# A change to a kernel

A Trainium2 kernel in Tile. Each change is traced through the code before it is run; then its result is given, and at the end why.

## The inputs

From the reference program:

~~~python
D_MODEL = 1024
BATCH = 1
SEQ = 2048
DEPTH = 1
CHUNK = 64
QBLOCK = 128
HEAD_DIM = 64
MIX_WIDTH = D_MODEL
A_HEADS = 4
A_WIDTH = A_HEADS * 2 * HEAD_DIM
B_HEADS = 8
B_WIDTH = B_HEADS * HEAD_DIM
IN_WIDTH = 6 * 512
D_FF = ((8 * D_MODEL // 3 + 255) // 256) * 256
PLE_DIM = 256
ROPE_THETA = 10000.0
LN_EPS = 1e-5
DEEPNORM_ALPHA = (2.0 * DEPTH) ** 0.25
DEEPNORM_BETA = (8.0 * DEPTH) ** -0.25
kernel_name = "hymba_diff_stickbreak_deepnorm_encoder"
_first_inputs = setup_inputs
_narrow_inputs = setup_inputs
~~~

The reference program's inputs, by name, type and shape:

~~~text
x: float32 [1, 2048, 1024]
p: float32 [1, 1, 2048, 256]
ln_emb_g: float32 [1024]
ln_emb_b: float32 [1024]
w_in: float32 [1, 1024, 3072]
lam_q1: float32 [1, 64]
lam_k1: float32 [1, 64]
lam_q2: float32 [1, 64]
lam_k2: float32 [1, 64]
subln_g: float32 [1, 128]
w_out: float32 [1, 1024, 1024]
ln1_g: float32 [1, 1024]
ln1_b: float32 [1, 1024]
w_ffn_gate: float32 [1, 1024, 2816]
w_ffn_up: float32 [1, 1024, 2816]
w_ffn_down: float32 [1, 2816, 1024]
ln2_g: float32 [1, 1024]
ln2_b: float32 [1, 1024]
w_ple_gate: float32 [1, 1024, 1024]
b_ple_gate: float32 [1, 1024]
w_ple_proj: float32 [1, 256, 1024]
ln3_g: float32 [1, 1024]
ln3_b: float32 [1, 1024]
~~~

## The kernel

This version passes the check below.

~~~python
import math
from contextlib import ExitStack
import numpy as np
import concourse.bass as bass
import concourse.tile as tile
from concourse import mybir
from concourse.masks import make_identity
F32 = mybir.dt.float32
F32R = mybir.dt.float32r
BF16 = mybir.dt.bfloat16
AF = mybir.ActivationFunctionType
ALU = mybir.AluOpType
AX = mybir.AxisListType
PSUM = bass.MemoryType.PSUM
DRAM = bass.MemoryType.DRAM
S = 2048
D = 1024
KT = D // 128
FF = 2816
NF = FF // 128
PLE = 256
TG = 512
NTG = S // TG
EPS = 1e-5
ALPHA = 2.0 ** 0.25
NEG = -1e30
LAM_INIT = 0.8 - 0.6 * math.exp(-0.3 * 0)
RS = 2.0 ** -11
def trunk(tc, ctx, a, out):
    nc = tc.nc
    vec, act, pe, pool, sync = nc.vector, nc.scalar, nc.tensor, nc.gpsimd, nc.sync
    def f(t):
        return t.bitcast(F32)
    const = ctx.enter_context(tc.tile_pool(name="const", bufs=1))
    dram = ctx.enter_context(tc.tile_pool(name="scratch", bufs=1, space=DRAM))
    h0_d = dram.tile([S, D], F32, name="h0_d")
    qA_d = dram.tile([8, 2, 64, S], F32, name="qA_d")
    kA_d = dram.tile([8, 2, 64, S], F32, name="kA_d")
    qB_d = dram.tile([8, 2, 64, S], F32, name="qB_d")
    kB_d = dram.tile([8, 2, 64, S], F32, name="kB_d")
    vA_d = dram.tile([S, 4, 2, 128], F32, name="vA_d")
    vB_d = dram.tile([S, 8, 2, 64], F32, name="vB_d")
    mix_d = dram.tile([KT, 128, S], F32, name="mix_d")
    hT_d = dram.tile([NTG, KT, 128, 2, TG], F32, name="hT_d")
    ident = const.tile([128, 128], F32, name="ident")
    make_identity(nc, ident)
    identb = const.tile([128, 128], BF16, name="identb")
    vec.tensor_copy(identb, ident)
    maskA = const.tile([128, 64], BF16, name="maskA")
    pool.memset(maskA, 0.0)
    pool.memset(maskA[0:64], NEG)
    maskB = const.tile([128, 128], BF16, name="maskB")
    pool.memset(maskB, 0.0)
    pool.affine_select(out=maskB, in_=maskB, pattern=[[-1, 128]], base=-1, channel_multiplier=1,
                       compare_op=ALU.is_ge, fill=NEG)
    mhalf = const.tile([128, 4], F32, name="mhalf")
    pool.memset(mhalf, -0.5)
    epst = const.tile([128, 1], F32, name="epst")
    pool.memset(epst, EPS)
    ones = const.tile([128, 128], F32, name="ones")
    pool.memset(ones, 1.0)
    neglam = const.tile([128, 1], F32, name="neglam")
    gs2 = const.tile([128, 1], F32, name="gs2")
    with tc.tile_pool(name="lamp", bufs=1) as lp:
        lam = lp.tile([128, 4, 64], F32, name="lam")
        for j, n in enumerate(("lam_q1", "lam_k1", "lam_q2", "lam_k2")):
            sync.dma_start(out=lam[:, j], in_=a[n].to_broadcast([128, 64]))
        pr = lp.tile([128, 2, 64], F32, name="pr")
        vec.tensor_tensor(out=pr, in0=lam[:, 0:4:2], in1=lam[:, 1:4:2], op=ALU.mult)
        sm = lp.tile([128, 2], F32, name="sm")
        vec.tensor_reduce(out=sm, in_=pr, axis=AX.X, op=ALU.add)
        ee = lp.tile([128, 2], F32, name="ee")
        act.activation(out=ee, in_=sm, func=AF.Exp)
        vec.tensor_tensor(out=neglam, in0=ee[:, 1:2], in1=ee[:, 0:1], op=ALU.subtract)
        vec.tensor_scalar(out=neglam, in0=neglam, scalar1=-LAM_INIT, scalar2=None, op0=ALU.add)
        gcol = lp.tile([128, 1], F32, name="gcol")
        sync.dma_start(out=gcol, in_=a["subln_g"])
        vec.tensor_scalar(out=gs2, in0=gcol, scalar1=(1.0 - LAM_INIT) * RS, scalar2=None, op0=ALU.mult)
    def mm3(ps, lh, ll, rh, rl, first, last):
        pe.matmul(ps, lh, rh, start=first, stop=False)
        pe.matmul(ps, lh, rl, start=False, stop=False)
        pe.matmul(ps, ll, rh, start=False, stop=last)
    def split(src, hi, lo, lo_eng=None, scale=None, early=0):
        if early:
            with tc.high_priority(early):
                return split(src, hi, lo, lo_eng, scale)
        if scale is None:
            act.activation(out=hi, in_=src, func=AF.Copy)
            (lo_eng or vec).tensor_tensor(out=lo, in0=src, in1=f(hi), op=ALU.subtract)
        else:
            act.activation(out=hi, in_=src, func=AF.Copy, scale=scale)
            (lo_eng or vec).scalar_tensor_tensor(out=lo, in0=src, scalar=scale, in1=f(hi),
                                                 op0=ALU.mult, op1=ALU.subtract)
    def load_gb(gp, *names):
        res = []
        for name in names:
            hs = []
            for i in range(2):
                t = gp.tile([128, 512], F32, name="gb", tag="gb")
                sync.dma_start(out=t, in_=a[name][:, 512 * i:512 * i + 512].to_broadcast([128, 512]))
                hs.append(t)
            res.append(hs)
        return res
    def layer_norm(sp, src, dst, g, b):
        st = sp.tile([128, 2, 6], F32, name="st", tag="st")
        for j in range(2):
            vec.bn_stats(out=st[:, j], in_=src[:, 512 * j:512 * j + 512])
        mv = sp.tile([128, 2], F32, name="mv", tag="mv")
        vec.bn_aggr(out=mv, in_=st)
        rstd = sp.tile([128, 2], F32, name="rstd", tag="rstd")
        pool.tensor_tensor(out=rstd[:, 1:2], in0=mv[:, 1:2], in1=epst, op=ALU.add)
        pool.tensor_tensor(out=rstd[:, 0:1], in0=rstd[:, 1:2], in1=mhalf[:, 0:1], op=ALU.pow)
        hs = [slice(0, 512), slice(512, 1024)]
        for j in range(2):
            vec.scalar_tensor_tensor(out=src[:, hs[j]], in0=src[:, hs[j]], scalar=mv[:, 0:1], in1=g[j],
                                     op0=ALU.subtract, op1=ALU.mult)
        for j in range(2):
            vec.scalar_tensor_tensor(out=dst[:, hs[j]], in0=src[:, hs[j]], scalar=rstd[:, 0:1], in1=b[j],
                                     op0=ALU.mult, op1=ALU.add)
    def to_T(tp, tag, hp, src_tiles, res):
        for k in range(KT):
            ps = tp.tile([128, TG], F32, name="ps", tag=tag)
            for j in range(4):
                pe.transpose(ps[:, 128 * j:128 * j + 128], src_tiles[j][:, 128 * k:128 * k + 128], ident)
            t = hp.tile([128, 2, TG], F32R, name="hT", tag="hT")
            split(ps, t[:, 0], t[:, 1])
            res.append(t)
            yield 0.44
    def load_w(wp, src, tag="w", bufs=None):
        n = src.shape[-1]
        raw = wp.tile([128, n], F32, name="raw", tag="raw", bufs=3)
        sync.dma_start(out=raw, in_=src)
        w = wp.tile([128, 2, n], F32R, name="w", tag=tag, bufs=bufs)
        split(raw, w[:, 0], w[:, 1], lo_eng=pool)
        return w
    def drain(g):
        for _ in g:
            pass
    def merge(*streams):
        drain(merged(*streams))
    def merged(*streams):
        st = [[x[0], float(x[1]), 0.0, x[2] if len(x) > 2 else 0.0] for x in streams]
        while st:
            s = min(st, key=lambda s: s[3] + (1 - s[3]) * s[2] / s[1])
            try:
                cost = next(s[0])
                s[2] += cost
                yield cost
            except StopIteration:
                st.remove(s)
    def advance(g, cost):
        for c in g:
            cost -= c
            if cost <= 0:
                break
    def w_cols(wp, w0, n, tag="w"):
        return [load_w(wp, a["w_in"][128 * k:128 * k + 128, w0:w0 + n], tag) for k in range(KT)]
    def project(c, hT, tg, wp, op, pp, js=None, ws=None):
        c0 = tg * TG
        if c in (0, 1):
            cs = op.tile([128, 2, TG], F32, name="cs", tag="cs", bufs=1)
            sync.dma_start(out=cs[:, 0], in_=a["cos"][:, c0:c0 + TG])
            sync.dma_start(out=cs[:, 1], in_=a["sin"][:, c0:c0 + TG])
            dst = qA_d if c == 0 else kA_d
            for j in js:
                ws = ws or w_cols(wp, 512 * c + 256 * j, 256)
                ps = []
                for hf in range(2):
                    p_ = pp.tile([128, TG], F32, name="pj", tag="pj")
                    m0 = 128 * hf
                    for k in range(KT):
                        mm3(p_, ws[k][:, 0, m0:m0 + 128], ws[k][:, 1, m0:m0 + 128],
                            hT[k][:, 0], hT[k][:, 1], k == 0, k == KT - 1)
                        yield 0.65
                    ps.append(p_)
                t = [op.tile([128, 2, TG], F32, name=f"rt{i}", tag="hl") for i in range(2)]
                for i in range(2):
                    vec.tensor_tensor(out=t[i][:, 0], in0=ps[i], in1=cs[:, i], op=ALU.mult)
                    vec.tensor_tensor(out=t[1 - i][:, 1], in0=ps[i], in1=cs[:, 1 - i], op=ALU.mult)
                pool.tensor_tensor(out=t[0][:, 0], in0=t[0][:, 0], in1=t[1][:, 0], op=ALU.subtract)
                pool.tensor_tensor(out=t[0][:, 1], in0=t[0][:, 1], in1=t[1][:, 1], op=ALU.add)
                for hf in range(2):
                    hl = op.tile([128, 2, TG], F32R, name="hl", tag="hl")
                    split(t[0][:, hf], hl[:, 0], hl[:, 1], scale=0.125 if c == 0 else None)
                    for s in range(2):
                        sync.dma_start(out=dst[4 * j:4 * j + 4, s, 32 * hf:32 * hf + 32, c0:c0 + TG],
                                       in_=f(hl[:, s]))
            return
        ws = ws or w_cols(wp, 512 * c, 512)
        if c in (3, 4):
            dst = qB_d if c == 3 else kB_d
            for m in range(4):
                p_ = pp.tile([128, TG], F32, name="pj", tag="pj")
                for k in range(KT):
                    mm3(p_, ws[k][:, 0, 128 * m:128 * m + 128], ws[k][:, 1, 128 * m:128 * m + 128],
                        hT[k][:, 0], hT[k][:, 1], k == 0, k == KT - 1)
                    yield 0.65
                hl = op.tile([128, 2, TG], F32R, name="hl", tag="hl")
                split(p_, hl[:, 0], hl[:, 1], scale=0.125 if c == 3 else None)
                for s in range(2):
                    sync.dma_start(out=dst[2 * m:2 * m + 2, s, :, c0:c0 + TG], in_=f(hl[:, s]))
        else:
            nh, hd = (4, 128) if c == 2 else (8, 64)
            dst = vA_d if c == 2 else vB_d
            for j in range(4):
                p_ = pp.tile([128, 512], F32, name="pj", tag="pj")
                t0 = 128 * j
                for k in range(KT):
                    mm3(p_, hT[k][:, 0, t0:t0 + 128], hT[k][:, 1, t0:t0 + 128],
                        ws[k][:, 0], ws[k][:, 1], k == 0, k == KT - 1)
                    yield 0.65
                hl = op.tile([128, nh, 2, hd], F32R, name="hl", tag="hl")
                split(p_.rearrange("p (h e) -> p h e", h=nh), hl[:, :, 0], hl[:, :, 1])
                sync.dma_start(out=dst[c0 + t0:c0 + t0 + 128], in_=f(hl))
    def stage_embed():
        with ExitStack() as es:
            pl = lambda n, bufs, **kw: es.enter_context(tc.tile_pool(name=n, bufs=bufs, reuse_waits="tile", **kw))
            hp, xp, sp, gp = pl("p_h", 16), pl("p_x", 2), pl("p_s", 4), pl("p_g", 4)
            wp, op = pl("p_w1", 8), pl("p_o1", 6)
            tp, pp = pl("p_tp", 2, space=PSUM), pl("p_pp", 6, space=PSUM)
            gb = []
            def embed(tg):
                tiles = []
                for j in range(4):
                    r0 = tg * TG + j * 128
                    ht = xp.tile([128, D], F32, name="ht", tag="ht", bufs=6)
                    sync.dma_start(out=ht, in_=a["x"][r0:r0 + 128])
                    if not gb:
                        gb.extend(load_gb(gp, "ln_emb_g", "ln_emb_b"))
                    layer_norm(sp, ht, ht, *gb)
                    sync.dma_start(out=h0_d[r0:r0 + 128], in_=ht)
                    tiles.append(ht)
                return tiles
            wres = {}
            def chunks(tg, hT, cs):
                for c in cs:
                    if c not in wres:
                        wres[c] = w_cols(wp, 512 * c, 512 if c == 2 else 256, f"w{c}")
                    yield from project(c, hT, tg, wp, op, pp, (0,), wres[c])
            def turn(tg, tiles, hT):
                yield from to_T(tp, "tp", hp, tiles, hT)
                for k in range(KT):
                    sync.dma_start(out=hT_d[tg, k], in_=f(hT[k]))
            hT = []
            drain(turn(0, embed(0), hT))
            for tg in range(NTG):
                if tg + 1 < NTG:
                    tiles = embed(tg + 1)
                drain(chunks(tg, hT, (0, 1)))
                nxt = []
                if tg + 1 < NTG:
                    merge((chunks(tg, hT, (2,)), 20.8), (turn(tg + 1, tiles, nxt), 3.5))
                else:
                    drain(chunks(tg, hT, (2,)))
                hT = nxt
    QG = 256
    HP = 200
    def heads_a(need, kp, ep, wp, sp, op, sc, tp, vp):
        pend = tail = nt = None
        for h in range(4):
            yield from need(h)
            kts = [[None] * 4 for _ in range(2)]
            vts = [None] * 4
            for qg in range(S // QG):
                box = []
                cs = 4 * (qg * 2 + 1.5) * 128 * 2 / 2400 + 0.2
                gens = [(scores_a(h, qg, kts, vts, box, kp, ep, sp, sc), cs)]
                if pend is not None:
                    gens.append(pend)
                if tail is not None:
                    gens.append((tail_a(*tail, sp, op, tp), 1.0, 0.1))
                yield from merged(*gens)
                tail = nt
                nt = []
                pend = (sums_a(h, qg, box, nt, wp, op, tp, vp), (qg + 1) * 1.07, 0.25)
        yield from pend[0]
        yield from tail_a(*tail, sp, op, tp)
        yield from tail_a(*nt, sp, op, tp)
    def scores_a(h, qg, kts, vts, box, kp, ep, sp, sc):
        q0 = qg * QG
        kb = q0 // 512
        if q0 % 512 == 0:
            for m in range(2):
                kt = kp.tile([128, 512], F32R, name="kt", tag="kt", bufs=8)
                sync.dma_start(out=f(kt), in_=kA_d[2 * h + m, :, :, 512 * kb:512 * kb + 512]
                               .rearrange("s d t -> (s d) t"))
                kts[m][kb] = kt
            vt = kp.tile([128, 4, 2, 128], F32R, name="vt", tag="vt", bufs=5)
            sync.dma_start(out=f(vt), in_=vA_d[512 * kb:512 * kb + 512, h]
                           .rearrange("(t p) s e -> p t s e", p=128))
            vts[kb] = vt
        qts = []
        for m in range(2):
            qt = kp.tile([128, 2, QG], F32R, name="qt", tag="qt", bufs=4)
            for r in range(2):
                sync.dma_start(out=f(qt[64 * r:64 * r + 64]),
                               in_=qA_d[2 * h + m, :, :, q0:q0 + QG].rearrange("s d t -> d s t"))
            qts.append(qt)
        ws = []
        l0s = sp.tile([128, 2], F32, name="l0s", tag="l0s")
        for t in range(2):
            nk = q0 + 128 * (t + 1)
            es_, ls = [], []
            for m in range(2):
                e = ep.tile([128, S], F32, name=f"e{m}", tag=f"e{m}", bufs=4 if m == 0 else 2)
                parts = [(k0, min(512, nk - k0)) for k0 in range(0, nk, 512)]
                np_ = len(parts)
                mx = sp.tile([128, 4], F32, name="mx", tag="mx")
                for i, (k0, w) in enumerate(parts):
                    ps = sc.tile([128, 512], F32, name="ps", tag="sc")
                    diag = i == np_ - 1
                    ks = kts[m][i][:, :w]
                    pe.matmul(ps[:, :w], qts[m][:, 0, 128 * t:128 * t + 128], ks, start=True, stop=False)
                    pe.matmul(ps[:, :w], qts[m][:, 1, 128 * t:128 * t + 128], ks, start=False, stop=not diag)
                    if diag:
                        pe.matmul(ps[:, w - 64:w], identb, maskA, start=False, stop=True)
                    vec.tensor_scalar(out=e[:, k0:k0 + w], in0=ps[:, :w], scalar1=-1.0,
                                      scalar2=mx[:, i - 1:i] if i else 3.0e38, op0=ALU.mult, op1=ALU.min,
                                      accum_out=mx[:, i:i + 1])
                    yield w * 2 / 2400
                l = sp.tile([128, 3], F32, name="l", tag="l")
                es2 = list(range(0, nk, 1024))
                for i, k0 in enumerate(es2):
                    ks = slice(k0, min(nk, k0 + 1024))
                    act.activation(out=e[:, ks], in_=e[:, ks], func=AF.Exp, scale=-1.0,
                                   bias=mx[:, np_ - 1:np_], accum_out=l[:, i:i + 1])
                if len(es2) > 1:
                    vec.tensor_tensor(out=l[:, 2:3], in0=l[:, 0:1], in1=l[:, 1:2], op=ALU.add)
                    l = l[:, 2:3]
                else:
                    l = l[:, 0:1]
                es_.append(e)
                ls.append(l)
            r = sp.tile([128, 1], F32, name="r", tag="r")
            vec.reciprocal(out=r, in_=ls[1])
            vec.scalar_tensor_tensor(out=r, in0=ls[0], scalar=neglam, in1=r,
                                     op0=ALU.mult, op1=ALU.mult)
            vec.tensor_scalar(out=l0s[:, t:t + 1], in0=ls[0], scalar1=RS, scalar2=None, op0=ALU.mult)
            for k0 in range(0, nk, 1024):
                ks = slice(k0, min(nk, k0 + 1024))
                vec.scalar_tensor_tensor(out=es_[0][:, ks], in0=es_[1][:, ks], scalar=r,
                                          in1=es_[0][:, ks], op0=ALU.mult, op1=ALU.add)
            ws.append(es_[0])
        box.extend((ws, l0s, list(vts)))
    def sums_a(h, qg, box, tail, wp, op, tp, vp):
        q0 = qg * QG
        ws, l0s, vts = box
        av = vp.tile([128, QG], F32, name="av", tag="av")
        last = q0 // 128 + 1
        def turned(i):
            ps = tp.tile([128, 2, QG], F32, name="pt", tag="tp")
            wt = wp.tile([128, 2, 2, QG], F32R, name="wt", tag="wt")
            for u in range(2):
                for j in range(2):
                    if i + u <= q0 // 128 + j:
                        pe.transpose(ps[:, u, 128 * j:128 * j + 128],
                                     ws[j][:, 128 * (i + u):128 * (i + u) + 128], ident)
            if i + 1 < last:
                split(ps, wt[:, 0], wt[:, 1], early=HP)
            else:
                split(ps[:, 0], wt[:, 0, 0], wt[:, 1, 0], early=HP)
                split(ps[:, 1, 128:], wt[:, 0, 1, 128:], wt[:, 1, 1, 128:], early=HP)
            return wt
        wt = turned(0)
        yield 0.45
        for i in range(0, last + 1, 2):
            nx = turned(i + 2) if i + 2 <= last else None
            for u in range(2):
                c0 = 128 if i + u == last else 0
                v = vts[(i + u) // 4]
                mm3(av[:, c0:], v[:, (i + u) % 4, 0], v[:, (i + u) % 4, 1],
                    wt[:, 0, u, c0:], wt[:, 1, u, c0:], i + u == 0, i + u == last)
            wt = nx
            yield 1.07 if i + 2 <= last else 0.64
        y = op.tile([128, QG], F32, name="y", tag="y", bufs=2)
        act.activation(out=y, in_=av, func=AF.Copy)
        sq = op.tile([128, QG], F32, name="sq", tag="sq")
        act.activation(out=sq, in_=av, func=AF.Square, scale=RS)
        tail.extend((h, q0, y, sq, l0s))
    def tail_a(h, q0, y, sq, l0s, sp, op, tp):
        ss = tp.tile([128, 2], F32, name="ss", tag="tp")
        for t in range(2):
            pe.matmul(ss[:, t:t + 1], sq[:, 128 * t:128 * t + 128], ones[:, 0:1], start=True, stop=True)
        le = sp.tile([128, 2], F32, name="le", tag="le")
        vec.scalar_tensor_tensor(out=le, in0=l0s, scalar=EPS, in1=l0s, op0=ALU.mult, op1=ALU.mult)
        den = sp.tile([128, 2], F32, name="den", tag="den")
        vec.scalar_tensor_tensor(out=den, in0=ss, scalar=1.0 / 128.0, in1=le, op0=ALU.mult, op1=ALU.add)
        rst = sp.tile([128, 2], F32, name="rst", tag="rst")
        pool.tensor_tensor(out=rst, in0=den, in1=mhalf[:, 0:2], op=ALU.pow)
        dg = op.tile([128, QG], F32, name="dg", tag="dg")
        for t in range(2):
            vec.tensor_scalar(out=dg[:, 128 * t:128 * t + 128], in0=ident, scalar1=rst[:, t:t + 1],
                              scalar2=None, op0=ALU.mult)
        yield 0.5
        rb = tp.tile([128, QG], F32, name="rb", tag="tp")
        pe.matmul(rb, ones, dg, start=True, stop=True)
        mo = op.tile([128, QG], F32, name="mo", tag="mo")
        vec.scalar_tensor_tensor(out=mo, in0=y, scalar=gs2, in1=rb, op0=ALU.mult, op1=ALU.mult)
        sync.dma_start(out=mix_d[h, :, q0:q0 + QG], in_=mo)
        yield 0.4
    rot = [0]
    def group_b(tg, ep, oms, sp, kp, wp, op, sc, tp, vp):
        q0 = tg * TG
        blocks = [(h, c, sub) for h in range(8) for c in range(tg, -1, -1) for sub in range(2)]
        st = {}
        def scores(blk, u):
            h, c, sub = blk
            if sub == 0 and u == 0:
                if c == tg:
                    qt = kp.tile([128, 2, TG], F32R, name="qt", tag="qt", bufs=2)
                    for r in range(2):
                        sync.dma_start(out=f(qt[64 * r:64 * r + 64]),
                                       in_=qB_d[h, :, :, q0:q0 + TG].rearrange("s d t -> d s t"))
                    cy = sp.tile([128, 4], F32, name="cy", tag="cy") if tg else None
                    st["q"] = qt, cy
                kt = kp.tile([128, 512], F32R, name="kt", tag="kt", bufs=2)
                sync.dma_start(out=f(kt), in_=kB_d[h, :, :, 512 * c:512 * c + 512].rearrange("s d t -> (s d) t"))
                vt = kp.tile([128, 4, 2, 64], F32R, name="vt", tag="vt", bufs=3)
                sync.dma_start(out=f(vt), in_=vB_d[512 * c:512 * c + 512, h].rearrange("(t p) s e -> p t s e", p=128))
                st["k"] = kt, vt
            qt, cy = st["q"]
            kt, vt = st["k"]
            if u == 0:
                st[blk] = [], vt
            t = 2 * sub + u
            diag = c == tg
            w = 128 * (t + 1) if diag else 512
            ps = sc.tile([128, 512], F32, name="ps", tag="sc")
            pe.matmul(ps[:, :w], qt[:, 0, 128 * t:128 * t + 128], kt[:, :w], start=True, stop=False)
            pe.matmul(ps[:, :w], qt[:, 1, 128 * t:128 * t + 128], kt[:, :w], start=False, stop=not diag)
            if diag:
                pe.matmul(ps[:, w - 128:w], identb, maskB, start=False, stop=True)
            om = oms[rot[0] % len(oms)]
            rot[0] += 1
            be = ep.tile([128, 512], F32, name="be", tag="be", bufs=6)
            pr = ep.tile([128, 513], F32, name="pr", tag="pr", bufs=2)
            act.activation(out=om[:, 512 - w:512], in_=ps[:, :w], func=AF.Sigmoid, scale=-1.0)
            act.activation(out=be[:, :w], in_=ps[:, :w], func=AF.Sigmoid)
            rev = om[:, 512:511 - w if w < 512 else None:-1]
            vec.tensor_tensor_scan(out=pr[:, w::-1], data0=rev, data1=rev,
                                   initial=1.0 if diag else cy[:, t:t + 1], op0=ALU.mult, op1=ALU.bypass)
            if c:
                vec.tensor_copy(out=cy[:, t:t + 1], in_=pr[:, 0:1])
            pool.tensor_tensor(out=be[:, :w], in0=be[:, :w], in1=pr[:, 1:w + 1], op=ALU.mult)
            st[blk][0].append(be)
            return w * 2 / 2400
        def turned(blk, p):
            h, c, sub = blk
            ws, vt = st[blk]
            pt = tp.tile([128, 2, 256], F32, name="pt", tag="tp")
            wt = wp.tile([128, 2, 2, 256], F32R, name="wt", tag="wt")
            cut = c == tg and p == sub
            for u in range(2):
                for j in range(u if cut else 0, 2):
                    i = 2 * p + u
                    pe.transpose(pt[:, u, 128 * j:128 * j + 128], ws[j][:, 128 * i:128 * i + 128], ident)
            if cut:
                split(pt[:, 0], wt[:, 0, 0], wt[:, 1, 0])
                split(pt[:, 1, 128:], wt[:, 0, 1, 128:], wt[:, 1, 1, 128:])
            else:
                split(pt, wt[:, 0], wt[:, 1])
            return wt, cut
        def sums(blk, p, wt, cut):
            h, c, sub = blk
            vt = st[blk][1]
            if c == tg and sub == 0 and p == 0:
                st["av"] = vp.tile([128, TG], F32, name="av", tag="av")
            av = st["av"]
            for u in range(2):
                i = 2 * p + u
                c0 = 128 if cut and u else 0
                o = av[:, 256 * sub + c0:256 * sub + 256]
                vs = vt[:, i].rearrange("p s e -> p (s e)")
                pe.matmul(o, vs, wt[:, 0, u, c0:], start=c == tg and sub == 0 and i == 0, stop=False)
                pe.matmul(o, vs, wt[:, 1, u, c0:], start=False, stop=c == 0 and sub == 1 and i == pairs(blk) * 2 - 1)
        def pairs(blk):
            return blk[2] + 1 if blk[1] == tg else 2
        def finish(h):
            av = st["av"]
            y = op.tile([64, TG], F32, name="yb", tag="y")
            act.activation(out=y, in_=av[64:128], func=AF.Copy)
            mo = op.tile([64, TG], F32, name="mob", tag="mo")
            vec.tensor_tensor(out=mo, in0=av[0:64], in1=y, op=ALU.add)
            r0 = 64 * (h % 2)
            sync.dma_start(out=mix_d[4 + h // 2, r0:r0 + 64, q0:q0 + TG], in_=mo)
        steps = [(blk, p) for blk in blocks for p in range(pairs(blk))]
        after = dict(zip(blocks, blocks[1:]))
        yield scores(blocks[0], 0)
        yield scores(blocks[0], 1)
        yield scores(blocks[1], 0)
        wt = turned(*steps[0])
        yield 0.44
        for n, (blk, p) in enumerate(steps):
            first, last = p == 0, p == pairs(blk) - 1
            nb = after.get(blk)
            if first and nb:
                yield scores(nb, 1)
            if last and nb and nb in after:
                yield scores(after[nb], 0)
            nx = turned(*steps[n + 1]) if n + 1 < len(steps) else None
            sums(blk, p, *wt)
            wt = nx
            yield 0.87
            if last and blk[1] == 0 and blk[2] == 1:
                finish(blk[0])
    def cost_b(tg):
        n = 8 * (tg * 4 * 512 + 1280)
        return n * 2 / 2400 + 8 * (tg * 4 + 3) * 0.87
    def dense(b_of):
        with ExitStack() as es:
            pl = lambda n, bufs, **kw: es.enter_context(tc.tile_pool(name=n, bufs=bufs, reuse_waits="tile", **kw))
            fp, w1, gp, sp, op = pl("d_f", 4), pl("d_w1", 4), pl("d_g", 4), pl("d_s", 4), pl("d_o", 2)
            tk, wp, hp = pl("d_t", 8), pl("d_w2", 5), pl("d_h", 12)
            gu, acc = pl("d_gu", 2, space=PSUM), pl("d_acc", 2, space=PSUM)
            def mixT(tg):
                res = []
                for k in range(KT):
                    raw = wp.tile([128, TG], F32, name="mraw", tag="raw", bufs=3)
                    sync.dma_start(out=raw, in_=mix_d[k, :, tg * TG:tg * TG + TG])
                    t = hp.tile([128, 2, TG], F32R, name="mT", tag="hT")
                    split(raw, t[:, 0], t[:, 1])
                    res.append(t)
                return res
            def part(lhs, ws, j):
                ps = acc.tile([128, 512], F32, name="acc", tag="acc")
                n = len(ws)
                for i in range(n):
                    l = lhs[i]
                    mm3(ps, l[:, 0, 128 * j:128 * j + 128], l[:, 1, 128 * j:128 * j + 128],
                        ws[i][:, 0], ws[i][:, 1], i == 0, i == n - 1)
                    yield 0.65
                return ps
            def w_tiles(name, ks, fh):
                return [load_w(wp, a[name][128 * k:128 * k + 128, 512 * fh:512 * fh + 512]) for k in ks]
            def add_to(s, ps, first):
                if first:
                    vec.scalar_tensor_tensor(out=s, in0=s, scalar=ALPHA, in1=ps, op0=ALU.mult, op1=ALU.add)
                else:
                    vec.tensor_tensor(out=s, in0=s, in1=ps, op=ALU.add)
            def out_proj(tg, ht, mT):
                load_h0(tg, ht)
                for p in range(2):
                    yield from out_part(p, ht, mT)
                drain(norm(ht, "ln1"))
            def load_h0(tg, ht):
                for j in range(4):
                    t = tk.tile([128, D], F32, name="tok", tag="tok")
                    r0 = tg * TG + 128 * j
                    sync.dma_start(out=t, in_=h0_d[r0:r0 + 128])
                    ht.append(t)
            def out_both(ht, mT):
                for p in range(2):
                    yield from out_part(p, ht, mT)
            def out_part(p, ht, mT):
                ks = range(4 * p, 4 * p + 4)
                for fh in range(2):
                    ws = w_tiles("w_out", ks, fh)
                    for j in range(4):
                        ps = yield from part([mT[k] for k in ks], ws, j)
                        add_to(ht[j][:, 512 * fh:512 * fh + 512], ps, p == 0)
            def norm(ht, name):
                g, b = load_gb(gp, name + "_g", name + "_b")
                for j in range(4):
                    layer_norm(sp, ht[j], ht[j], g, b)
                    yield 1.0
            def normed_T(ht, name, hT):
                yield from norm(ht, name)
                yield 2.0
                yield from to_T(acc, "acc", hp, ht, hT)
            def gate_up(m, hT):
                pss = []
                for name in ("w_ffn_gate", "w_ffn_up"):
                    ps = gu.tile([128, TG], F32, name="gu", tag="gu")
                    for kh in range(2):
                        raw = w1.tile([128, 4, 128], F32, name="w1r", tag="w1r", bufs=2)
                        sync.dma_start(out=raw, in_=a[name][m, :, 4 * kh:4 * kh + 4])
                        w = w1.tile([128, 2, 4, 128], F32R, name="w1", tag="w1")
                        split(raw, w[:, 0], w[:, 1], lo_eng=pool)
                        for k in range(4):
                            kk = 4 * kh + k
                            mm3(ps, w[:, 0, k], w[:, 1, k], hT[kk][:, 0], hT[kk][:, 1], kk == 0, kk == KT - 1)
                            yield 0.65
                    pss.append(ps)
                sg = op.tile([128, TG], F32, name="sg", tag="sg")
                act.activation(out=sg, in_=pss[0], func=AF.Sigmoid)
                vec.tensor_tensor(out=sg, in0=sg, in1=pss[0], op=ALU.mult)
                vec.tensor_tensor(out=sg, in0=sg, in1=pss[1], op=ALU.mult)
                ft = fp.tile([128, 2, TG], F32R, name="ft", tag="ft")
                split(sg, ft[:, 0], ft[:, 1])
                return ft
            PF = 3
            parts = [list(range(m, min(m + PF, NF))) for m in range(0, NF, PF)]
            def ffn(h1, hT, fts, p0, p1):
                for p, ms in list(enumerate(parts))[p0:p1]:
                    for m in ms + [ms[-1] + 1]:
                        if m < NF and m not in fts:
                            fts[m] = yield from gate_up(m, hT)
                    for fh in range(2):
                        ws = w_tiles("w_ffn_down", ms, fh)
                        for j in range(4):
                            ps = yield from part([fts[m] for m in ms], ws, j)
                            add_to(h1[j][:, 512 * fh:512 * fh + 512], ps, p == 0)
            def embedded(tg, use):
                pT = []
                for k in range(2):
                    raw = wp.tile([128, TG], F32, name="praw", tag="raw", bufs=3)
                    sync.dma_start(out=raw, in_=a["pT"][128 * k:128 * k + 128, tg * TG:tg * TG + TG])
                    t = hp.tile([128, 2, TG], F32R, name="pT", tag="hT")
                    split(raw, t[:, 0], t[:, 1])
                    pT.append(t)
                for fh in range(2):
                    ws = w_tiles("w_ple_proj", range(2), fh)
                    for j in range(4):
                        ps = yield from part(pT, ws, j)
                        use(j, slice(512 * fh, 512 * fh + 512), ps)
            def ple(tg, h2, hT, es_=None):
                bg, = load_gb(gp, "b_ple_gate")
                gts = [fp.tile([128, D], F32, name="gt", tag="ft") for _ in range(4)]
                def gated(j, fs, e):
                    vec.tensor_tensor(out=gts[j][:, fs], in0=gts[j][:, fs], in1=e, op=ALU.mult)
                    add_to(h2[j][:, fs], gts[j][:, fs], True)
                for p in range(2):
                    ks = range(4 * p, 4 * p + 4)
                    for fh in range(2):
                        fs = slice(512 * fh, 512 * fh + 512)
                        ws = w_tiles("w_ple_gate", ks, fh)
                        for j in range(4):
                            ps = yield from part([hT[k] for k in ks], ws, j)
                            vec.tensor_tensor(out=gts[j][:, fs], in0=gts[j][:, fs] if p else bg[fh], in1=ps,
                                              op=ALU.add)
                            if p:
                                act.activation(out=gts[j][:, fs], in_=gts[j][:, fs], func=AF.Sigmoid)
                                if es_:
                                    gated(j, fs, es_[j][:, fs])
                if not es_:
                    yield from embedded(tg, gated)
                drain(norm(h2, "ln3"))
                for j in range(4):
                    r0 = tg * TG + 128 * j
                    sync.dma_start(out=out[r0:r0 + 128], in_=h2[j])
            h1, hT = [], []
            drain(out_proj(0, h1, mixT(0)))
            drain(to_T(acc, "acc", hp, h1, hT))
            for tg in range(1, NTG):
                drain(b_of(tg))
            for tg in range(NTG):
                more = tg + 1 < NTG
                drain(ffn(h1, hT, {}, 0, len(parts)))
                h2, h1, h2T, hT = h1, [], [], []
                if more:
                    mT = mixT(tg + 1)
                    load_h0(tg + 1, h1)
                    merge((out_both(h1, mT), 41.6), (normed_T(h2, "ln2", h2T), 9.5))
                    merge((ple(tg, h2, h2T), 52.0), (normed_T(h1, "ln1", hT), 9.5))
                else:
                    es_ = [tk.tile([128, D], F32, name="e", tag="tok") for _ in range(4)]
                    def keep(j, fs, ps):
                        act.activation(out=es_[j][:, fs], in_=ps, func=AF.Copy)
                    drain(norm(h2, "ln2"))
                    drain(embedded(tg, keep))
                    drain(to_T(acc, "acc", hp, h2, h2T))
                    drain(ple(tg, h2, h2T, es_))
    with ExitStack() as pes:
        stage_embed()
        wp = pes.enter_context(tc.tile_pool(name="p_w", bufs=9, reuse_waits="tile"))
        op = pes.enter_context(tc.tile_pool(name="p_o", bufs=5, reuse_waits="tile"))
        hp = pes.enter_context(tc.tile_pool(name="q_h", bufs=8, reuse_waits="tile"))
        def filler(tg, cs, pp):
            hT = []
            for k in range(KT):
                t = hp.tile([128, 2, TG], F32R, name="hTq", tag="hT")
                sync.dma_start(out=f(t), in_=hT_d[tg, k])
                hT.append(t)
            for c in cs:
                yield from project(c, hT, tg, wp, op, pp, (1,))
        with ExitStack() as es:
            pl = lambda n, bufs, **kw: es.enter_context(tc.tile_pool(name=n, bufs=bufs, reuse_waits="tile", **kw))
            kp, ep, ap_, sp, aop = pl("a_k", 2), pl("a_e", 1), pl("a_w", 2), pl("a_s", 6), pl("a_o", 1)
            pp = pl("a_pp", 2, space=PSUM)
            sc, tp, vp = pl("a_sc", 3, space=PSUM), pl("a_tp", 2, space=PSUM), pl("a_vp", 1, space=PSUM)
            left = [0]
            def fill():
                for tg in range(4):
                    yield from filler(tg, (0, 1), pp)
                left[0] = 1
                for tg in range(3):
                    yield from filler(tg, (3, 4, 5), pp)
            fg = fill()
            def need(h):
                if h == 2:
                    while not left[0]:
                        yield next(fg)
            with tc.manual_schedule(engines={mybir.EngineType.PE}):
                merge((heads_a(need, kp, ep, ap_, sp, aop, sc, tp, vp), 8 * 17408 * 2 / 2400 + 4 * 36 * 1.07 + 32),
                      (fg, 83.2 + 3 * 62.4))
        bes = ExitStack()
        pl = lambda n, bufs, **kw: bes.enter_context(
            tc.tile_pool(name=n, bufs=bufs, reuse_waits="tile", side="right", **kw))
        kp, ep, ap_, sp, aop, cp = pl("b_k", 2), pl("b_e", 1), pl("b_w", 2), pl("b_s", 3), pl("b_o", 1), pl("b_c", 1)
        oms = []
        for i in range(2):
            om = cp.tile([128, 513], F32, name=f"om{i}")
            pool.memset(om[:, 512:513], 1.0)
            oms.append(om)
        def b_of(tg):
            return group_b(tg, ep, oms, sp, kp, ap_, aop, sc, tp, vp)
        with ExitStack() as es:
            pl0 = lambda n, bufs: es.enter_context(tc.tile_pool(name=n, bufs=bufs, space=PSUM, reuse_waits="tile"))
            sc, tp, vp, pp = pl0("b0_sc", 3), pl0("b0_tp", 2), pl0("b0_vp", 1), pl0("b_pp", 2)
            drain(b_of(0))
            drain(filler(3, (3, 4, 5), pp))
        sc, tp, vp = pl("b_sc", 2, space=PSUM), pl("b_tp", 1, space=PSUM), pl("b_vp", 1, space=PSUM)
    dense(b_of)
    bes.close()
_ORDER = ["x", "pT", "ln_emb_g", "ln_emb_b", "w_in", "cos", "sin", "lam_q1", "lam_k1", "lam_q2", "lam_k2",
          "subln_g", "w_out", "ln1_g", "ln1_b", "w_ffn_gate", "w_ffn_up", "w_ffn_down", "ln2_g", "ln2_b",
          "w_ple_gate", "b_ple_gate", "w_ple_proj", "ln3_g", "ln3_b"]
def layout(inputs):
    i = {k: np.asarray(v) for k, v in inputs.items()}
    o = {"x": i["x"][0], "pT": i["p"][0, 0].T}
    for n in ("ln_emb_g", "ln_emb_b"):
        o[n] = i[n].reshape(1, D)
    for n in ("lam_q1", "lam_k1", "lam_q2", "lam_k2", "ln1_g", "ln1_b", "ln2_g", "ln2_b", "b_ple_gate",
              "ln3_g", "ln3_b"):
        o[n] = i[n]
    o["subln_g"] = i["subln_g"].reshape(128, 1)
    w = i["w_in"][0]
    parts = []
    for c in range(6):
        p = w[:, 512 * c:512 * c + 512]
        if c < 2:
            p = p.reshape(D, 2, 4, 2, 32).transpose(0, 1, 3, 2, 4).reshape(D, 512)
        parts.append(p)
    o["w_in"] = np.concatenate(parts, axis=1)
    inv = (np.float32(1) / (10000.0 ** (np.arange(0, 64, 2) / 64)).astype(np.float32)).astype(np.float32)
    ang = inv[:, None] * np.arange(S, dtype=np.float32)[None, :]
    o["cos"] = np.tile(np.cos(ang), (4, 1))
    o["sin"] = np.tile(np.sin(ang), (4, 1))
    for n in ("w_out", "w_ffn_down", "w_ple_gate", "w_ple_proj"):
        o[n] = i[n][0]
    for n in ("w_ffn_gate", "w_ffn_up"):
        o[n] = i[n][0].reshape(KT, 128, NF, 128).transpose(2, 1, 0, 3)
    return {k: np.ascontiguousarray(o[k]) for k in _ORDER}
def kernel(**inputs):
    import concourse.bacc as bacc
    from concourse.bass_utils import run_bass_kernel_spmd
    nc = bacc.Bacc("TRN2", target_bir_lowering=False, num_devices=1)
    lay = layout(inputs)
    arrays, aps = {}, {}
    for name, v in lay.items():
        arrays[f"in_{name}_dram"] = v
        aps[name] = nc.dram_tensor(f"in_{name}_dram", v.shape, mybir.dt.from_np(v.dtype), kind="ExternalInput").ap()
    out = nc.dram_tensor("out_0_dram", (S, D), F32, kind="ExternalOutput").ap()
    with tile.TileContext(nc, schedule_with_timeline_sim=True) as tc, ExitStack() as ctx:
        trunk(tc, ctx, aps, out)
    r = run_bass_kernel_spmd(nc, [arrays], core_ids=[0])
    return r.results[0]["out_0_dram"].reshape(1, S, D)
~~~

## The check

Each version is built for the chip and then run in the instruction-level simulator with its race detector on. The run must end, and the outputs must be finite and agree with the reference within bounds. A version can fail by a data race, a semaphore race, a deadlock, NaN or inf, wrong values, a read of memory that it has not written, or a refusal by the build. The simulator fills memory that was never written with NaN and refuses most reads of bytes that still belong to an earlier tile. Tile gives a tile its slot at its first write; tiles of one tag take their slots in the order in which the code first writes them, while other ready work may be reordered; a deadlock over slots is found when the kernel is built.

## Change 1, to the kernel above

~~~diff
--- before.py
+++ after.py
@@ -349,7 +349,7 @@
         last = q0 // 128 + 1
         def turned(i):
             ps = tp.tile([128, 2, QG], F32, name="pt", tag="tp")
-            wt = wp.tile([128, 2, 2, QG], F32R, name="wt", tag="wt")
+            wt = wp.tile([128, 2, 2, QG], F32R, name="wt", tag="wt", bufs=3)
             for u in range(2):
                 for j in range(2):
                     if i + u <= q0 // 128 + j:
@@ -361,40 +361,44 @@
                 split(ps[:, 0], wt[:, 0, 0], wt[:, 1, 0], early=HP)
                 split(ps[:, 1, 128:], wt[:, 0, 1, 128:], wt[:, 1, 1, 128:], early=HP)
             return wt
-        wt = turned(0)
-        yield 0.45
+        wts = [turned(0)]
+        yield 0.43
+        if last > 1:
+            wts.append(turned(2))
+            yield 0.43
         for i in range(0, last + 1, 2):
-            nx = turned(i + 2) if i + 2 <= last else None
+            if i + 4 <= last:
+                wts.append(turned(i + 4))
+            wt = wts.pop(0)
             for u in range(2):
                 c0 = 128 if i + u == last else 0
                 v = vts[(i + u) // 4]
                 mm3(av[:, c0:], v[:, (i + u) % 4, 0], v[:, (i + u) % 4, 1],
                     wt[:, 0, u, c0:], wt[:, 1, u, c0:], i + u == 0, i + u == last)
-            wt = nx
-            yield 1.07 if i + 2 <= last else 0.64
-        y = op.tile([128, QG], F32, name="y", tag="y", bufs=2)
+            yield 1.07 if i + 4 <= last else 0.64
+        y = op.tile([128, QG], F32, name="y", tag="y", bufs=1)
         act.activation(out=y, in_=av, func=AF.Copy)
-        sq = op.tile([128, QG], F32, name="sq", tag="sq")
+        sq = op.tile([128, QG], F32, name="sq", tag="sq", bufs=1)
         act.activation(out=sq, in_=av, func=AF.Square, scale=RS)
         tail.extend((h, q0, y, sq, l0s))
     def tail_a(h, q0, y, sq, l0s, sp, op, tp):
         ss = tp.tile([128, 2], F32, name="ss", tag="tp")
         for t in range(2):
             pe.matmul(ss[:, t:t + 1], sq[:, 128 * t:128 * t + 128], ones[:, 0:1], start=True, stop=True)
-        le = sp.tile([128, 2], F32, name="le", tag="le")
+        le = sp.tile([128, 2], F32, name="le", tag="le", bufs=2)
         vec.scalar_tensor_tensor(out=le, in0=l0s, scalar=EPS, in1=l0s, op0=ALU.mult, op1=ALU.mult)
-        den = sp.tile([128, 2], F32, name="den", tag="den")
+        den = sp.tile([128, 2], F32, name="den", tag="den", bufs=2)
         vec.scalar_tensor_tensor(out=den, in0=ss, scalar=1.0 / 128.0, in1=le, op0=ALU.mult, op1=ALU.add)
-        rst = sp.tile([128, 2], F32, name="rst", tag="rst")
+        rst = sp.tile([128, 2], F32, name="rst", tag="rst", bufs=2)
         pool.tensor_tensor(out=rst, in0=den, in1=mhalf[:, 0:2], op=ALU.pow)
-        dg = op.tile([128, QG], F32, name="dg", tag="dg")
+        dg = op.tile([128, QG], F32, name="dg", tag="sq", bufs=1)
         for t in range(2):
             vec.tensor_scalar(out=dg[:, 128 * t:128 * t + 128], in0=ident, scalar1=rst[:, t:t + 1],
                               scalar2=None, op0=ALU.mult)
         yield 0.5
         rb = tp.tile([128, QG], F32, name="rb", tag="tp")
         pe.matmul(rb, ones, dg, start=True, stop=True)
-        mo = op.tile([128, QG], F32, name="mo", tag="mo")
+        mo = op.tile([128, QG], F32, name="mo", tag="mo", bufs=1)
         vec.scalar_tensor_tensor(out=mo, in0=y, scalar=gs2, in1=rb, op0=ALU.mult, op1=ALU.mult)
         sync.dma_start(out=mix_d[h, :, q0:q0 + QG], in_=mo)
         yield 0.4
@@ -675,7 +679,9 @@
                 yield from project(c, hT, tg, wp, op, pp, (1,))
         with ExitStack() as es:
             pl = lambda n, bufs, **kw: es.enter_context(tc.tile_pool(name=n, bufs=bufs, reuse_waits="tile", **kw))
-            kp, ep, ap_, sp, aop = pl("a_k", 2), pl("a_e", 1), pl("a_w", 2), pl("a_s", 6), pl("a_o", 1)
+            kp, ep, sp = pl("a_k", 2), pl("a_e", 1), pl("a_s", 6)
+            ap_ = sp
+            aop = sp
             pp = pl("a_pp", 2, space=PSUM)
             sc, tp, vp = pl("a_sc", 3, space=PSUM), pl("a_tp", 2, space=PSUM), pl("a_vp", 1, space=PSUM)
             left = [0]
~~~

### Trace

1. The hunks in order.
 - `wt` (pool `wp`, tag `wt`) takes `bufs=3`; the pool gave it 2.
 - `sums_a` keeps a list `wts`. It turns pairs 0 and 2 before the loop and pair `i + 4` inside it, pops one per trip, and has new yield costs.
 - `y` goes from 2 slots to 1. `sq` has `bufs=1`, as its pool gave before.
 - In `tail_a`, `le`, `den` and `rst` have 2 slots instead of 6.
 - `dg` moves from tag `dg` to tag `sq` with `bufs=1`. `mo` keeps 1 slot.
 - Pools `a_w` and `a_o` disappear; `ap_` and `aop` now name `a_s`.

2. Space. Bytes per partition while `a_s` is open, with small tiles rounded up to 32 bytes:
 - const: 512+256+128+256+512 + 4*32 = 1792.
 - `p_w`: 3*2048 + 9*4096 = 43008. `p_o`: 4096 + 5*4096 = 24576. `q_h`: 8*4096 = 32768.
 - `a_k`: kt 8*2048, vt 5*4096, qt 4*2048 = 45056. `a_e`: 6*8192 = 49152.
 - `a_s`: wt 3*4096 = 12288; y, sq/dg and mo 3*1024 = 3072; l0s, mx, l, r 24*32 = 768; le, den, rst 6*32 = 192. Together 16320.
 - Sum: 212672. The Trainium skill's SBUF page gives 224 KiB less 16 KiB of descriptor scratch, about 208 KiB, which is 212992. The total fits, with at most about 300 bytes to spare. The margin is thin, and the rounding is an assumption, but no overflow is shown. PSUM pools are unchanged: 2+3+2+1 = 8 banks.

3. Pairs turned and consumed.
 - `qg=0`: `last=1`, so `wts=[turned(0)]`. `last > 1` is false. Trip i=0 pops pair 0, and the list is empty.
 - `qg=1`: `last=3`. Pairs 0 and 2 are turned, and neither trip adds one (4<=3 and 6<=3 are false). Two pops.
 - `qg=7`: `last=15`. Pairs 0 and 2 come first; trips i=0 to 10 add 4 to 14, and trips 12 and 14 add none. That makes eight turned and eight popped, in order. Every `mm3` reads the pair that matches its `i`.

4. Can the deeper `wt` pipeline block? In trip i=0, pairs 0, 2 and 4 are live in three slots. Pair 6 is coded after the `mm3` calls of pair 0, which free its slot. The `pt` PSUM tile of pair 4 needs the slot of pair 0, freed by the split of pair 0 on ScalarE and VectorE; nothing on TensorE behind pair 4 is needed for that. No cycle here. `wt` of the last pair (`last` = i+1) leaves `wt[:, :, 1, :128]` unwritten, and `c0 = 128` keeps `mm3` off it.

5. Can `y` with one slot, and the shared `sq` tag, block in steady state? Number the query groups n = 0..31 over all heads. Inside `merged`, tail(n) runs beside sums(n+1). The tail starts at key 0.1, and after its `yield 0.5` stands at 0.1 + 0.9*0.5 = 0.55. Sums has start 0.25 and cost (qg+1)*1.07. Its yields add up to 0.43+0.64 = 1.07 for qg=0, and 0.86 + (qg-1)*1.07 + 1.28 = (qg+1)*1.07 from qg=1 on. Its last `next`, which writes `y` and `sq`, therefore comes at key about 1.0. The tail's second part, at 0.55, is coded before that. The `sq` tag is first written in the order sq(n), dg(n), sq(n+1): dg(n) needs ss(n) on TensorE done, and sq(n+1) needs rb(n) done. Both are earlier in TensorE order. `y(n+1)` needs mo(n), also earlier. The steady state holds.

6. Does the same order hold after the loop? In the last iteration (n=31) the streams are scores(31), sums(30) and tail(29). Then `tail = nt` holds group 30, and `pend` is sums(31). The closing lines are `yield from pend[0]`, `yield from tail_a(*tail, sp, op, tp)`, `yield from tail_a(*nt, sp, op, tp)`. These are sequential, with no interleaving among themselves. The other stream of the outer `merge` is filler and uses none of these tags. All of sums(31) is coded before any of tail(30).

7. Tag `sq` with its one slot, in code order from there: sq(30), sq(31), dg(30), dg(31).
 - sq(31) needs sq(30) released. Its readers are the `ss` matmuls of tail(30), which follow the sums(31) matmuls on TensorE and need nothing from sq(31). That can happen.
 - dg(30) is the next first write of the tag and needs sq(31) released. The readers of sq(31) are the `ss` matmuls of tail(31).
 - TensorE is under `tc.manual_schedule(engines={mybir.EngineType.PE})`, so its code order is kept: ss(30), rb(30), ss(31), rb(31). `pe.matmul(rb, ones, dg, ...)` of tail(30) stands before ss(31) and reads dg(30).
 - The cycle: dg(30) waits for ss(31), ss(31) stands behind rb(30), and rb(30) waits for dg(30). dg(30) cannot be placed ahead of sq(31), because tiles of one tag are first written in code order.

8. Did the earlier version have this cycle? There `dg` had its own tag, so dg(30) waited only for rb(29), and sq(31) only for ss(30). `y` had two slots, so y(31) took the slot of y(29). The cycle comes from the new `tag="sq"`. The one-slot `y` alone only makes y(31) wait for mo(30), which does not depend on y(31); but mo(30) needs rb(30), so it is now stuck as well.

9. Remaining places. `le`, `den` and `rst` with 2 slots are consumed inside one tail in order, so no cycle arises. Sharing pool `a_s` keeps the tags distinct: `wt`, `y`, `sq` and `mo` do not meet `l0s`, `mx`, `l` or `r`. `dg` and `sq` have the same shape and dtype, so the slot size fits. Engines and operands are unchanged.

10. Weighing. Space is tight but adds up, and the indices and the steady state are sound. The drain at the end of `heads_a` closes a cycle over the single `sq` slot on every schedule that keeps tag order and TensorE code order. The forecast is a deadlock over slots, found when the kernel is built.

Verdict before the run: it deadlocks (chance of passing: 4 in 100).

### Result

The version deadlocked.

~~~text
DeadlockException: Deadlock detected!
Tile y_9704 (needed by I-9705, InstActivation from kernel.py::380) is waiting for a slot of tag 'y' (without tag= or offset=, a tile's tag is its name) of pool 'a_s' (bufs=1); all of that tag's slots are held by y_9540.
Tile hTq_10538 (needed by I-10539, InstDMACopy from kernel.py::676) is waiting for a slot of tag 'hT' of pool 'q_h' (bufs=8); all of that tag's slots are held by hTq_10534, hTq_10536, hTq_8150, hTq_8152, hTq_8154, hTq_8156, hTq_8158, hTq_8160.
Tile w_10567 (needed by I-10568, InstActivation from kernel.py::88) is waiting for a slot of tag 'w' (without tag= or offset=, a tile's tag is its name) of pool 'p_w' (bufs=9); all of that tag's slots are held by w_10552, w_10557, w_10562, w_9328, w_9333, w_9338, w_9343, w_9348, w_9353.
Tile raw_10580 (needed by I-10581, InstDMACopy from kernel.py::132) is waiting for a slot of tag 'raw' (without tag= or offset=, a tile's tag is its name) of pool 'p_w' (bufs=3); all of that tag's slots are held by raw_10565, raw_10570, raw_10575.
If the tiles on a line above must be live at the same time, raise bufs= for their tag or give some of them another tag.
  line 760, in kernel: with tile.TileContext(nc, schedule_with_timeline_sim=True) as tc, ExitStack() as ctx:
~~~

## Trying a fix

Steps 6 and 7 found it. The message's y_9704, held off by y_9540, fits y(31) behind y(30), which awaits mo(30). A repair must code tail(30) before sums(31); a separate dg slot would need 1024 bytes where step 2 leaves at most about 300.

~~~diff
--- before.py
+++ after.py
@@ -274,6 +274,6 @@
                 nt = []
                 pend = (sums_a(h, qg, box, nt, wp, op, tp, vp), (qg + 1) * 1.07, 0.25)
+        yield from tail_a(*tail, sp, op, tp)
         yield from pend[0]
-        yield from tail_a(*tail, sp, op, tp)
         yield from tail_a(*nt, sp, op, tp)
     def scores_a(h, qg, kts, vts, box, kp, ep, sp, sc):
~~~

After the loop `tail` already holds group 30, so `tail_a` can run before `pend[0]`. The `sq` tag is then written sq(30), dg(30), sq(31), dg(31), and each wait points to earlier TensorE work; y(31) follows mo(30). The list `nt` is still unpacked only after sums(31) fills it. No bytes are added. The remaining risk is the thin margin or a fault hidden behind the deadlock; both look small. Chance of passing: 91 in 100.

The patched version passed the check.

The run confirms that the closing order was the fault; the patched version was not run on a chip. It cures the fault and keeps all of the change. It gives up the head start of sums(31) on TensorE, now behind `ss` and `rb` of tail(30). "A repair must code tail(30) before sums(31)" asks too much: `dg(30)` need only be first written before `sq(31)`, with `rb(30)` still before `ss(31)` on TensorE. Merging the two streams, as the loop does, would also give that order.

## Why change 1 failed

The rule, from the check's text, is that tiles of one tag are first written in code order, here joined by the kept TensorE order of `manual_schedule`. Before the change the same closing lines were protected by `dg`'s own tag, and the two `y` slots kept `y(31)` from waiting for `mo(30)`.

On a chip. The build stops while the instructions are being ordered, so no program exists and nothing reaches a chip.

The trace in hindsight. The forecast before the first run was right, and steps 6 and 7 decided it; they hold. The message reports the wait on `y`, which step 8 covers by naming `mo(30)` as stuck too. It lists no wait on `sq`, so the exact edge that closed the cycle stays open: y(31) placed before sq(31), or rb(30) before ss(31). Either one closes a cycle only because `dg(30)` is first written after `sq(31)` in the shared tag, and the patched version reverses that order.

The recount of step 2 gives 212672 bytes again, with the 32-byte rounding still an assumption. The patched version adds no tile and passed, so the space did fit. The keys of step 5 hold.

To carry over. When a change moves a tile onto another tile's one-slot tag in a software pipeline, write out the first-write order of that tag in the closing drain as well as in the loop. Check that no later group's tile comes before one that the earlier group still needs, if the later tile's write or release waits for that earlier group's work, as it does here.
